# Front-loaded expert-row gathers spread over a second pool, and the engine split of the one-hot weight tables

A Trainium2 kernel in Tile, reviewed for correctness before it was run.

## The reference

~~~python
import math
import jax, jax.numpy as jnp
from jax import lax
import numpy as np
D_MODEL = 1024
BATCH = 1
SEQ = 1024
DEPTH = 1
CHUNK = 64
HEAD_DIM = 64
D_A = 384
HEADS_A = D_A // HEAD_DIM
D_B = 256
HEADS_B = D_B // HEAD_DIM
D_C = 384
HEADS_C = D_C // HEAD_DIM
D_MIX = D_A + D_B + D_C
IN_COLS = 2 * D_A + 3 * D_B + 2 * D_C
CONV_A_WIDTH = 31
CONV_B_WIDTH = 3
SG_BLOCK = 128
PEER_HEADS = 8
D_KEY = 256
N_KEYS = 128
N_EXPERTS = N_KEYS * N_KEYS
TOPK = 16
PEER_BLOCK = 128
PLE_DIM = 256
EPS = 1e-6
kernel_name = "hybrid_conv_sgmlp_peer_trunk"
def rmsnorm(x, g):
    xf = x.astype(jnp.float32)
    y = xf * lax.rsqrt(jnp.mean(xf * xf, axis=-1, keepdims=True) + EPS)
    return (y * g.astype(jnp.float32)).astype(x.dtype)
def group_layernorm(x, g, b, heads):
    shp = x.shape
    xf = x.astype(jnp.float32).reshape(shp[:-1] + (heads, shp[-1] // heads))
    m = jnp.mean(xf, axis=-1, keepdims=True)
    var = jnp.mean(jnp.square(xf - m), axis=-1, keepdims=True)
    y = ((xf - m) * lax.rsqrt(var + EPS)).reshape(shp)
    return (y * g.astype(jnp.float32) + b.astype(jnp.float32)).astype(x.dtype)
def causal_dwconv(x, w):
    k = w.shape[0]
    return lax.conv_general_dilated(
        x, w.astype(x.dtype)[:, None, :], window_strides=(1,), padding=[(k - 1, 0)],
        dimension_numbers=("NWC", "WIO", "NWC"), feature_group_count=x.shape[-1])
def conformer_conv(za, conv_w, conv_b, ln_g, ln_b):
    val, gate = jnp.split(za, 2, axis=-1)
    y = val * jax.nn.sigmoid(gate)
    y = causal_dwconv(y, conv_w) + conv_b.astype(y.dtype)
    y = group_layernorm(y, ln_g, ln_b, HEADS_A)
    return jax.nn.silu(y)
def short_gated_conv(zb, conv_w):
    bg, cg, xb = jnp.split(zb, 3, axis=-1)
    return bg * causal_dwconv(cg * xb, conv_w)
def spatial_gating(zc, ln_g, ln_b, w_s, b_s):
    u, v = jnp.split(zc, 2, axis=-1)
    bsz, s, _ = v.shape
    v = group_layernorm(v, ln_g, ln_b, HEADS_C)
    vb = v.reshape(bsz, s // SG_BLOCK, SG_BLOCK, HEADS_C, HEAD_DIM)
    pos = jnp.arange(SG_BLOCK)
    mask = (pos[None, :] // CHUNK) <= (pos[:, None] // CHUNK)
    ws = jnp.where(mask[None], w_s, 0).astype(v.dtype)
    mixed = jnp.einsum("hij,bnjhc->bnihc", ws, vb) + b_s.T.astype(v.dtype)[None, None, :, :, None]
    return u * mixed.reshape(bsz, s, D_C)
def peer(n, w_q, sub_keys, expert_u, expert_v):
    bsz, s, d = n.shape
    t = bsz * s
    nf = n.reshape(t, d)
    q = (nf @ w_q).reshape(t, PEER_HEADS, D_KEY)
    q1, q2 = q[..., : D_KEY // 2], q[..., D_KEY // 2:]
    s1 = jnp.einsum("thd,hkd->thk", q1, sub_keys[:, 0])
    s2 = jnp.einsum("thd,hkd->thk", q2, sub_keys[:, 1])
    v1, i1 = lax.top_k(s1, TOPK)
    v2, i2 = lax.top_k(s2, TOPK)
    cand = (v1[..., :, None] + v2[..., None, :]).reshape(t, PEER_HEADS, TOPK * TOPK)
    vals, ci = lax.top_k(cand, TOPK)
    e1 = jnp.take_along_axis(i1, ci // TOPK, axis=-1)
    e2 = jnp.take_along_axis(i2, ci % TOPK, axis=-1)
    idx = (e1 * N_KEYS + e2).reshape(t, PEER_HEADS * TOPK)
    gates = jax.nn.softmax(vals.astype(jnp.float32), axis=-1).astype(n.dtype)
    gates = gates.reshape(t, PEER_HEADS * TOPK)
    nblk = t // PEER_BLOCK
    def block(args):
        xb, ib, gb = args
        ug = expert_u[ib]
        act = jax.nn.gelu(jnp.einsum("td,tkd->tk", xb, ug)) * gb
        vg = expert_v[ib]
        return jnp.einsum("tk,tkd->td", act, vg)
    out = lax.map(block, (nf.reshape(nblk, PEER_BLOCK, d),
                          idx.reshape(nblk, PEER_BLOCK, PEER_HEADS * TOPK),
                          gates.reshape(nblk, PEER_BLOCK, PEER_HEADS * TOPK)))
    return out.reshape(bsz, s, d)
def setup_inputs(seed: int = 0) -> dict:
    key = jax.random.key(seed)
    ks = jax.random.split(key, 24)
    L, D = DEPTH, D_MODEL
    nrm = lambda k, shp, sc: jax.random.normal(k, shp, jnp.float32) * sc
    gain = lambda k, shp: 1.0 + 0.05 * jax.random.normal(k, shp, jnp.float32)
    return {
        "x": nrm(ks[0], (BATCH, SEQ, D), 1.0),
        "p": nrm(ks[1], (DEPTH, BATCH, SEQ, PLE_DIM), 1.0),
        "g_mix": gain(ks[2], (L, D)),
        "w_in": nrm(ks[3], (L, D, IN_COLS), D ** -0.5),
        "conv_a_w": nrm(ks[4], (L, CONV_A_WIDTH, D_A), CONV_A_WIDTH ** -0.5),
        "conv_a_b": nrm(ks[5], (L, D_A), 0.02),
        "ln_a_g": gain(ks[6], (L, D_A)),
        "ln_a_b": nrm(ks[7], (L, D_A), 0.02),
        "conv_b_w": nrm(ks[8], (L, CONV_B_WIDTH, D_B), CONV_B_WIDTH ** -0.5),
        "ln_c_g": gain(ks[9], (L, D_C)),
        "ln_c_b": nrm(ks[10], (L, D_C), 0.02),
        "w_s": nrm(ks[11], (L, HEADS_C, SG_BLOCK, SG_BLOCK), 0.5 * SG_BLOCK ** -0.5),
        "b_s": gain(ks[12], (L, HEADS_C, SG_BLOCK)),
        "w_out": nrm(ks[13], (L, D_MIX, D), D_MIX ** -0.5),
        "g_ffn": gain(ks[14], (L, D)),
        "w_q": nrm(ks[15], (L, D, PEER_HEADS * D_KEY), D ** -0.5),
        "sub_keys": nrm(ks[16], (L, PEER_HEADS, 2, N_KEYS, D_KEY // 2), (D_KEY // 2) ** -0.5),
        "expert_u": nrm(ks[17], (L, N_EXPERTS, D), D ** -0.5),
        "expert_v": nrm(ks[18], (L, N_EXPERTS, D), 0.1),
        "g_ple": gain(ks[19], (L, D)),
        "w_pe": nrm(ks[20], (L, PLE_DIM, D), PLE_DIM ** -0.5),
        "w_pg": nrm(ks[21], (L, D, D), D ** -0.5),
        "g_final": gain(ks[22], (D,)),
    }
def reference(x, p, g_mix, w_in, conv_a_w, conv_a_b, ln_a_g, ln_a_b, conv_b_w, ln_c_g, ln_c_b,
              w_s, b_s, w_out, g_ffn, w_q, sub_keys, expert_u, expert_v, g_ple, w_pe, w_pg,
              g_final):
    h = x
    for i in range(DEPTH):
        a = rmsnorm(h, g_mix[i])
        z = a @ w_in[i]
        za = z[..., : 2 * D_A]
        zb = z[..., 2 * D_A: 2 * D_A + 3 * D_B]
        zc = z[..., 2 * D_A + 3 * D_B:]
        ya = conformer_conv(za, conv_a_w[i], conv_a_b[i], ln_a_g[i], ln_a_b[i])
        yb = short_gated_conv(zb, conv_b_w[i])
        yc = spatial_gating(zc, ln_c_g[i], ln_c_b[i], w_s[i], b_s[i])
        h = h + jnp.concatenate([ya, yb, yc], axis=-1) @ w_out[i]
        h = h + peer(rmsnorm(h, g_ffn[i]), w_q[i], sub_keys[i], expert_u[i], expert_v[i])
        gate = jax.nn.sigmoid(rmsnorm(h, g_ple[i]) @ w_pg[i])
        h = h + (p[i] @ w_pe[i]) * gate
    return rmsnorm(h, g_final)
_drawn_inputs = setup_inputs
def setup_inputs(seed=0):
    import zlib
    import numpy as np
    out = dict(_drawn_inputs(seed))
    spreads = {}
    factors = {'conv_a_b': 4.803,
     'ln_a_g': 3.258,
     'ln_a_b': 8.0,
     'ln_c_g': 5.779,
     'ln_c_b': 23.134,
     'b_s': 2.678,
     'g_ffn': 6.657,
     'g_ple': 38.203}
    for name, (base, spread) in spreads.items():
        noise = np.random.default_rng([zlib.crc32(name.encode()), seed]).standard_normal(out[name].shape)
        drawn = base * np.exp(spread * noise) if base else spread * noise
        out[name] = __import__('jax').numpy.asarray(drawn.astype(out[name].dtype))
    for name, factor in factors.items():
        out[name] = (out[name] * factor).astype(out[name].dtype)
    return out
~~~

## The kernel before

This version passed the check below.

~~~python
from contextlib import ExitStack
import concourse.bass as bass
import concourse.tile as tile
from concourse import mybir
from concourse._compat import with_exitstack
from concourse.masks import make_identity
F32 = mybir.dt.float32
F32R = mybir.dt.float32r
BF = mybir.dt.bfloat16
I32 = mybir.dt.int32
U32 = mybir.dt.uint32
AF = mybir.ActivationFunctionType
OP = mybir.AluOpType
AX = mybir.AxisListType
P = 128
D = 1024
S = 1024
EPS = 1e-6
NEG = -3.4028234663852886e38
NH = 8
K = 16
@with_exitstack
def trunk(ctx: ExitStack, tc: tile.TileContext, x, pT, w_inF, w_inV, chan, ln_c, w_sT, b_s, w_out, g_row,
          w_q, skT, expert_u, expert_uT, expert_v, w_pe, w_pg, out):
    nc = tc.nc
    const = ctx.enter_context(tc.tile_pool(name="const", bufs=1))
    small = ctx.enter_context(tc.tile_pool(name="small", bufs=4))
    pick = ctx.enter_context(tc.tile_pool(name="pick", bufs=3))
    dram = ctx.enter_context(tc.tile_pool(name="dram", bufs=1, space=bass.MemoryType.DRAM))
    def row_const(pool, name, src, i, n):
        t = pool.tile([P, n], F32, name=name)
        nc.sync.dma_start(t, bass.AP(tensor=src.tensor, offset=src.offset + i * n, ap=[[0, P], [1, n]]))
        return t
    ident = const.tile([P, P], F32, name="ident")
    make_identity(nc, ident)
    half = const.tile([P, 8], F32, name="half")
    nc.vector.memset(half, -0.5)
    eps = const.tile([P, 1], F32, name="eps")
    nc.vector.memset(eps, EPS)
    ch = const.tile([P, chan.shape[1]], F32, name="ch")
    nc.sync.dma_start(ch, chan)
    o = 93
    conv_a_b, ln_a_g, ln_a_b = ch[:, o:o + 3], ch[:, o + 3:o + 6], ch[:, o + 6:o + 9]
    conv_b_w = ch[:, o + 9:o + 15]
    g_mix, g_ple = ch[:, o + 15:o + 23], ch[:, o + 23:o + 31]
    g_ffn = row_const(const, "g_ffn", g_row, 0, D)
    rB = const.tile([P, 8], F32, name="rB")
    UAT, GAT, RATE = 6, 6, 3
    TAB, MIX = "PAPA", "PVPV"
    FG, BG = 3, 5
    DENSE = (1, 2, 3, 4)
    MIXED = 0
    GATHER = (5, 6, 7)
    UE, WR = 1, 8
    NA = len(DENSE)
    TABLE = DENSE + (MIXED,)
    NT = len(TABLE)
    h1d = [dram.tile([P, D], F32, name=f"h1d{t}") for t in range(8)]
    h2d = {t: dram.tile([P, D], F32, name=f"h2d{t}") for t in GATHER}
    nTd = dram.tile([P, 8, NA * P], F32, name="nTd")
    TG = 32
    Wd = {t: dram.tile([P, P // TG, P, TG], F32, name=f"Wd{t}") for t in TABLE}
    SPLIT_IN, SPLIT_OUT, SPLIT_Q = (), (), (0,)
    CHUNKS = (3, 4, 5, 6, 7, 0, 1, 2)
    fctx = ExitStack()
    work = fctx.enter_context(tc.tile_pool(name="work", bufs=2))
    gath = fctx.enter_context(tc.tile_pool(name="gathF", bufs=FG))
    group = fctx.enter_context(tc.tile_pool(name="group", bufs=1))
    wstream = fctx.enter_context(tc.tile_pool(name="wstream", bufs=2))
    rowp = fctx.enter_context(tc.tile_pool(name="rowp", bufs=2))
    fconst = fctx.enter_context(tc.tile_pool(name="fconst", bufs=1))
    wbp = fctx.enter_context(tc.tile_pool(name="wbp", bufs=2))
    psum = fctx.enter_context(tc.tile_pool(name="psum", bufs=2, space=bass.MemoryType.PSUM))
    blk = fconst.tile([P, P], F32, name="blk")
    iota = fconst.tile([P, P], F32, name="iota")
    nc.gpsimd.iota(iota, pattern=[[1, P]], base=0, channel_multiplier=0, allow_small_or_imprecise_dtypes=True)
    iotaP = psum.tile([P, P], F32, name="iotaP", bufs=1)
    nc.vector.tensor_copy(iotaP, iota)
    nc.vector.memset(blk, 0.0)
    nc.vector.memset(blk[0:64, 0:64], 1.0 / 64)
    nc.vector.memset(blk[64:128, 64:128], 1.0 / 64)
    HB = 4
    iota16 = fconst.tile([P, K, HB * K], BF, name="iota16")
    nc.gpsimd.iota(iota16, pattern=[[1, K], [0, HB * K]], base=0, channel_multiplier=0,
                   allow_small_or_imprecise_dtypes=True)
    lnc = fconst.tile([P, 2, 384], F32, name="lnc")
    nc.sync.dma_start(lnc, bass.AP(tensor=ln_c.tensor, offset=ln_c.offset, ap=[[0, P], [384, 2], [1, 384]]))
    wsT = fconst.tile([P, 6, P], F32, name="wsT")
    nc.sync.dma_start(wsT, w_sT)
    nc.vector.memset(wsT[64:128, :, 0:64], 0.0)
    bs = fconst.tile([P, 3, P], F32, name="bs")
    for h in range(2):
        nc.sync.dma_start(bs[h * 64:h * 64 + 64],
                          bass.AP(tensor=b_s.tensor, offset=b_s.offset + h * P, ap=[[0, 64], [2 * P, 3], [1, P]]))
    halo_a = fconst.tile([P, 3, 30], F32, name="halo_a")
    nc.vector.memset(halo_a, 0.0)
    halo_b = fconst.tile([P, 2, 2], F32, name="halo_b")
    nc.vector.memset(halo_b, 0.0)
    def rms(h, junk, tag, r=None, eng=nc.vector):
        ss = small.tile([P, 2], F32, name="ss" + tag)
        nc.scalar.activation(junk, h, AF.Square, accum_out=ss[:, 0:1])
        eng.tensor_scalar(ss[:, 1:2], ss[:, 0:1], 1.0 / D, EPS, op0=OP.mult, op1=OP.add)
        if r is None:
            r = small.tile([P, 1], F32, name="r" + tag)
        nc.gpsimd.tensor_tensor(r, ss[:, 1:2], half[:, 0:1], op=OP.pow)
        return r
    def transpose_rows(dst, src, g=None, tag="mm"):
        for c0 in range(0, 8, 4):
            pt = psum.tile([P, 4, P], F32, name=tag)
            for c in range(4):
                nc.tensor.transpose(pt[:, c], src[:, (c0 + c) * P:(c0 + c + 1) * P], ident)
            if g is None:
                nc.scalar.copy(dst[:, c0:c0 + 4], pt)
            else:
                for c in range(4):
                    nc.scalar.activation(dst[:, c0 + c], pt[:, c], AF.Copy, scale=g[:, c0 + c:c0 + c + 1])
    def in_halves(full, parts, order=range(8)):
        T = full.shape[2]
        lie = [gath.tile([P, 4, T], F32R, name=n, bufs=b) for n, b in (("g", FG), ("g", FG), ("g", FG), ("hrow", 1))]
        hi = {c: lie[2 * (i // 4)][:, i % 4] for i, c in enumerate(order)}
        lo = {c: lie[2 * (i // 4) + 1][:, i % 4] for i, c in enumerate(order)}
        for p in parts:
            for c in order:
                nc.scalar.copy(hi[c][:, p], full[:, c, p])
                nc.gpsimd.tensor_tensor(lo[c][:, p], full[:, c, p], hi[c][:, p].bitcast(F32), op=OP.subtract)
        return [(hi[c], lo[c]) for c in range(8)]
    def weight_halves(*raws):
        w = wbp.tile([P, 2, 2, 8, P], F32R, name="st")
        for i, raw in enumerate(raws):
            nc.scalar.copy(w[:, 0, i], raw)
            nc.gpsimd.tensor_tensor(w[:, 1, i], raw, w[:, 0, i].bitcast(F32), op=OP.subtract)
        return w
    def add_up(out, a, b):
        order = CHUNKS
        steps = [(a[c][x_], b[c][y_]) for x_, y_ in ((0, 0), (0, 1), (1, 0)) for c in order]
        for i, (a_, b_) in enumerate(steps):
            nc.tensor.matmul(out, a_, b_, start=i == 0, stop=i == len(steps) - 1)
    picks, keys, weights, turn = {}, {}, {}, [0]
    def mix_in(t0, nt):
        T = nt * P
        aT = group.tile([P, 8, T], F32, name="aT")
        for t in range(nt):
            a = rowp.tile([P, D], F32, name="a")
            nc.sync.dma_start(a, x[(t0 + t) * P:(t0 + t + 1) * P])
            r = rms(a, rowp.tile([P, D], BF, name="junk1", bufs=1), "1")
            nc.scalar.activation(a, a, AF.Copy, scale=r)
            transpose_rows(aT[:, :, t * P:(t + 1) * P], a, g_mix, tag="z")
        if t0 in SPLIT_IN:
            aH = in_halves(aT, [slice(t * P, (t + 1) * P) for t in range(nt)])
        yT = group.tile([P, 8, T], F32, name="yT")
        def zchunks(*js):
            pz = psum.tile([P, 2, T], F32, name="z")
            if t0 in SPLIT_IN:
                raws = []
                turn[0] += 1
                for j in js:
                    raws.append(wstream.tile([P, 8, P], F32, name=("w1", "w3")[turn[0] % 2], bufs=2))
                    nc.sync.dma_start(raws[-1], w_inF[j])
                w = weight_halves(*raws)
                for i in range(len(js)):
                    add_up(pz[:, i], [(w[:, 0, i, c], w[:, 1, i, c]) for c in range(8)], aH)
                return [pz[:, i] for i in range(len(js))]
            for i, j in enumerate(js):
                w = wstream.tile([P, 8, P], F32, name="w1", bufs=2)
                nc.sync.dma_start(w, w_inF[j])
                for c in range(8):
                    nc.tensor.matmul(pz[:, i], w[:, c], aT[:, c], start=c == 0, stop=c == 7)
            return [pz[:, i] for i in range(len(js))]
        yas, accs = [], []
        for j in range(3):
            pg, pv = zchunks(3 + j, j)
            sg = work.tile([P, T], F32, name="sg")
            nc.scalar.activation(sg, pg, AF.Sigmoid)
            ya = work.tile([P, 30 + T], F32, name="ya", bufs=3)
            nc.scalar.copy(ya[:, 0:30], halo_a[:, j])
            nc.vector.tensor_mul(ya[:, 30:], pv, sg)
            nc.scalar.copy(halo_a[:, j], ya[:, T:T + 30])
            yas.append(ya)
        for j in range(3):
            acc = work.tile([P, T], F32, name="cacc", bufs=3)
            nc.scalar.activation(acc, yas[j][:, 0:T], AF.Identity, scale=ch[:, j * 31:j * 31 + 1],
                                 bias=conv_a_b[:, j:j + 1])
            accs.append(acc)
        for k in range(1, 31):
            for j in range(3):
                nc.vector.scalar_tensor_tensor(accs[j], yas[j][:, k:k + T], ch[:, j * 31 + k:j * 31 + k + 1],
                                               accs[j], op0=OP.mult, op1=OP.add)
        for j in range(2):
            pc, px = zchunks(8 + j, 10 + j)
            cg = work.tile([P, T], F32, name="sg")
            nc.scalar.copy(cg, pc)
            m = work.tile([P, 2 + T], F32, name="mb")
            nc.scalar.copy(m[:, 0:2], halo_b[:, j])
            nc.vector.tensor_mul(m[:, 2:], px, cg)
            nc.scalar.copy(halo_b[:, j], m[:, T:T + 2])
            acc = work.tile([P, T], F32, name="bacc")
            nc.scalar.activation(acc, m[:, 0:T], AF.Copy, scale=conv_b_w[:, j * 3:j * 3 + 1])
            for k in range(1, 3):
                nc.vector.scalar_tensor_tensor(acc, m[:, k:k + T], conv_b_w[:, j * 3 + k:j * 3 + k + 1], acc,
                                               op0=OP.mult, op1=OP.add)
            pb, = zchunks(6 + j)
            nc.vector.tensor_mul(yT[:, 3 + j], pb, acc)
        vn = group.tile([P, nt, 384], F32, name="vn")
        for ss in ((0, 1), (2,)) if t0 in SPLIT_IN else ():
            raws = []
            turn[0] += 1
            for s in ss:
                raws.append(wstream.tile([P, 8, P], F32, name=("w1", "w3")[turn[0] % 2], bufs=2))
                nc.sync.dma_start(raws[-1], w_inV[s])
            w, n = weight_halves(*raws), len(ss)
            wh, wl = [w[:, x_] if n == 2 else w[:, x_, 0:1].to_broadcast([P, 2, 8, P]) for x_ in range(2)]
            for t in range(nt):
                pv = psum.tile([P, 2, P], F32, name="z")
                p = slice(t * P, (t + 1) * P)
                add_up(pv, [(h_[:, p], l_[:, p]) for h_, l_ in aH], [(wh[:, :, c], wl[:, :, c]) for c in range(8)])
                nc.scalar.copy(vn[:, t, ss[0] * P:(ss[0] + n) * P].rearrange("p (a c) -> p a c", a=n), pv[:, 0:n])
        for s in () if t0 in SPLIT_IN else range(3):
            wv = wstream.tile([P, 8, P], F32, name="w1", bufs=2)
            nc.sync.dma_start(wv, w_inV[s])
            for t in range(nt):
                pv = psum.tile([P, 2, 64], F32, name="z")
                for c in range(8):
                    nc.tensor.matmul(pv, aT[:, c, t * P:(t + 1) * P], wv[:, c], start=c == 0, stop=c == 7)
                nc.scalar.copy(vn[:, t, s * P:s * P + P], pv.rearrange("p h c -> p (h c)"))
        for t in range(nt):
            st = small.tile([P, 4, 6], F32, name="st")
            vc = vn[:, t].rearrange("p (h c) -> p h c", h=6)
            nc.vector.tensor_reduce(st[:, 0], vc, axis=AX.X, op=OP.add)
            nc.vector.tensor_scalar(st[:, 1], st[:, 0], 1.0 / 64, None, op0=OP.mult)
            nc.vector.tensor_sub(vc, vc, st[:, 1, :, None].to_broadcast([P, 6, 64]))
            sq = work.tile([P, 6, 64], F32, name="vsq", bufs=1)
            nc.scalar.activation(sq, vc, AF.Square)
            nc.vector.tensor_reduce(st[:, 2], sq, axis=AX.X, op=OP.add)
            nc.vector.tensor_scalar(st[:, 3], st[:, 2], 1.0 / 64, EPS, op0=OP.mult, op1=OP.add)
            rv = small.tile([P, 6], F32, name="rv")
            nc.gpsimd.tensor_tensor(rv, st[:, 3], half[:, 0:6], op=OP.pow)
            nc.vector.tensor_mul(vc, vc, rv[:, :, None].to_broadcast([P, 6, 64]))
            nc.vector.tensor_mul(vn[:, t], vn[:, t], lnc[:, 0])
            nc.vector.tensor_add(vn[:, t], vn[:, t], lnc[:, 1])
        for js in ((0, 1), (2,)):
            for j, pu in zip(js, zchunks(*[12 + j for j in js])):
                u = work.tile([P, nt, P], F32, name="sg")
                nc.scalar.copy(u.rearrange("p a b -> p (a b)"), pu)
                pm = psum.tile([P, nt, P], F32, name="z")
                for t in range(nt):
                    for h in range(2):
                        hh = 2 * j + h
                        nc.tensor.matmul(pm[h * 64:h * 64 + 64, t], vn[:, t, hh * 64:hh * 64 + 64], wsT[:, hh],
                                         start=True, stop=True)
                mx = work.tile([P, nt, P], F32, name="bacc")
                nc.vector.tensor_add(mx, pm, bs[:, j:j + 1].to_broadcast([P, nt, P]))
                nc.vector.tensor_mul(yT[:, 5 + j].rearrange("p (a b) -> p a b", a=nt), mx, u)
        for j in range(3):
            acc = accs[j]
            pm = psum.tile([P, 2, T], F32, name="z")
            nc.tensor.matmul(pm[:, 0], blk, acc, start=True, stop=True)
            xc = work.tile([P, T], F32, name="xc")
            nc.vector.tensor_sub(xc, acc, pm[:, 0])
            sq = work.tile([P, T], F32, name="csq")
            nc.scalar.activation(sq, xc, AF.Square)
            nc.tensor.matmul(pm[:, 1], blk, sq, start=True, stop=True)
            rs = work.tile([P, T], F32, name="csq")
            nc.scalar.activation(rs, pm[:, 1], AF.Sqrt, bias=eps)
            nc.vector.reciprocal(rs, rs)
            nc.vector.tensor_mul(xc, xc, rs)
            nc.scalar.activation(yT[:, j], xc, AF.Silu, bias=ln_a_b[:, j:j + 1], scale=ln_a_g[:, j:j + 1])
        return yT
    def mix_out(t0, nt, yT):
        T = nt * P
        nT = group.tile([P, 8, T], F32, name="nT")
        hs = rowp.tile([P, nt, D], F32, name="h", bufs=1)
        nc.sync.dma_start(hs, x[t0 * P:(t0 + nt) * P].rearrange("(t p) d -> p t d", p=P))
        if t0 in SPLIT_OUT:
            yH = in_halves(yT, [slice(0, T)], CHUNKS)
        for s in range(0, 8, 2) if t0 in SPLIT_OUT else ():
            raws = []
            for i in range(2):
                raws.append(wstream.tile([P, 8, P], F32, name=("wo", "w3")[s // 2 % 2], bufs=2))
                nc.sync.dma_start(raws[-1], w_out[s + i])
            w = weight_halves(*raws)
            po = psum.tile([P, nt, 2 * P], F32, name="mm")
            for t in range(nt):
                p = slice(t * P, (t + 1) * P)
                add_up(po[:, t].rearrange("p (a c) -> p a c", a=2), [(h_[:, p], l_[:, p]) for h_, l_ in yH],
                       [(w[:, 0, :, c], w[:, 1, :, c]) for c in range(8)])
            h = hs[:, :, s * P:s * P + 2 * P]
            nc.vector.tensor_add(h, po, h)
            fill()
        for s in () if t0 in SPLIT_OUT else range(8):
            w = wstream.tile([P, 8, P], F32, name="wo", bufs=2)
            nc.sync.dma_start(w, w_out[s])
            po = psum.tile([P, nt, P], F32, name="mm")
            for t in range(nt):
                for c in range(8):
                    nc.tensor.matmul(po[:, t], yT[:, c, t * P:(t + 1) * P], w[:, c], start=c == 0, stop=c == 7)
            h = hs[:, :, s * P:s * P + P]
            nc.vector.tensor_add(h, po, h)
            fill()
        for t in range(nt):
            h = hs[:, t]
            nc.sync.dma_start(h1d[t0 + t], h)
            r = rms(h, rowp.tile([P, D], BF, name="junk2", bufs=1), "2", rB[:, t0 + t:t0 + t + 1])
            nc.vector.scalar_tensor_tensor(h, h, r, g_ffn, op0=OP.mult, op1=OP.mult)
            transpose_rows(nT[:, :, t * P:(t + 1) * P], h)
        own = [t for t in range(nt) if t0 + t in DENSE]
        if own:
            a0 = DENSE.index(t0 + own[0]) * P
            nc.sync.dma_start(nTd[:, :, a0:a0 + len(own) * P], nT[:, :, own[0] * P:(own[-1] + 1) * P])
        if t0 in SPLIT_Q:
            return in_halves(nT, [slice(t * P, (t + 1) * P) for t in range(nt)])
        return nT
    def choose(t0, nt, nT):
        T = nt * P
        top = []
        for t in range(nt):
            tv = work.tile([P, 2, NH, K], F32, name="tv")
            ti = work.tile([P, 2, NH, K], U32, name="ti")
            top.append((tv, ti))
        for h in range(NH):
            pq = psum.tile([P, 2, T], F32, name="mm")
            sk = wstream.tile([P, 2, P], F32, name="sk", bufs=2)
            nc.sync.dma_start(sk, skT[:, 2 * h:2 * h + 2])
            if t0 in SPLIT_Q:
                raws = []
                for side in range(2):
                    raws.append(wstream.tile([P, 8, P], F32, name=("w3", "wo")[h % 2], bufs=2))
                    nc.sync.dma_start(raws[-1], w_q[2 * h + side])
                w = weight_halves(*raws)
                for side in range(2):
                    add_up(pq[:, side], [(w[:, 0, side, c], w[:, 1, side, c]) for c in range(8)], nT)
            for side in () if t0 in SPLIT_Q else range(2):
                w = wstream.tile([P, 8, P], F32, name="w3", bufs=2)
                nc.sync.dma_start(w, w_q[2 * h + side])
                for c in range(8):
                    nc.tensor.matmul(pq[:, side], w[:, c], nT[:, c], start=c == 0, stop=c == 7)
            q = work.tile([P, 2, T], F32, name="q", bufs=1)
            nc.scalar.copy(q, pq)
            ps = psum.tile([P, nt, 2, P], F32, name="mm")
            s = work.tile([P, nt, 2, P], F32, name="s")
            for t in range(nt):
                for side in range(2):
                    nc.tensor.matmul(ps[:, t, side], q[:, side, t * P:(t + 1) * P], sk[:, side],
                                     start=True, stop=True)
            nc.scalar.copy(s, ps)
            for t in range(nt):
                tv, ti = top[t]
                for side in range(2):
                    top16(tv[:, side, h], ti[:, side, h], s[:, t, side])
            fill()
        for t in range(nt):
            picks[t0 + t] = select(t0 + t, *top[t])
    filler = []
    def fill():
        for _ in range(RATE):
            while filler:
                if next(filler[0], None) is None:
                    filler.pop(0)
                    continue
                break
    def top16(v, i, s):
        nc.vector.max(v[:, 0:8], s)
        nc.vector.max_index(i[:, 0:8], v[:, 0:8], s)
        s2 = work.tile([P, s.shape[1]], F32, name="s2", bufs=4)
        nc.vector.match_replace(s2, v[:, 0:8], s, NEG)
        nc.vector.max(v[:, 8:16], s2)
        nc.vector.max_index(i[:, 8:16], v[:, 8:16], s2)
    def select(t, tv, ti):
        cand = work.tile([P, NH, 80], F32, name="cand", bufs=1)
        v1, v2 = tv[:, 0], tv[:, 1]
        nc.vector.tensor_add(cand[:, :, 0:16], v1[:, :, 0:1].to_broadcast([P, NH, 16]), v2)
        nc.vector.tensor_add(cand[:, :, 16:72].rearrange("p h (i j) -> p h i j", i=7),
                             v1[:, :, 1:8, None].to_broadcast([P, NH, 7, 8]),
                             v2[:, :, None, 0:8].to_broadcast([P, NH, 7, 8]))
        nc.vector.tensor_add(cand[:, :, 72:80], v1[:, :, 8:16], v2[:, :, 0:1].to_broadcast([P, NH, 8]))
        vals = work.tile([P, NH, K], F32, name="vals")
        pos = work.tile([P, NH, K], U32, name="pos")
        for h in range(NH):
            top16(vals[:, h], pos[:, h], cand[:, h])
        f = work.tile([P, 5, NH * K], BF, name="pf")
        p_ = pos.rearrange("p h k -> p (h k)")
        sh = work.tile([P, NH * K], U32, name="sh")
        nc.vector.tensor_scalar(sh, p_, 3, None, op0=OP.logical_shift_right)
        nc.vector.tensor_copy(f[:, 0], p_)
        nc.vector.tensor_scalar(f[:, 1], sh, -1.0, 0.0, op0=OP.add, op1=OP.max)
        nc.vector.scalar_tensor_tensor(f[:, 1], f[:, 0], -64.0, f[:, 1], op0=OP.add, op1=OP.max)
        ib = work.tile([P, 2, NH * K], BF, name="ib")
        nc.vector.tensor_copy(ib[:, 0], f[:, 1])
        nc.vector.tensor_scalar(f[:, 2], f[:, 1], 8.0, 8.0, op0=OP.mult, op1=OP.add)
        nc.vector.scalar_tensor_tensor(f[:, 2], f[:, 1], 64.0, f[:, 2], op0=OP.add, op1=OP.min)
        nc.vector.tensor_scalar(f[:, 3], f[:, 1], 0.0, 8.0, op0=OP.is_equal, op1=OP.mult)
        nc.vector.tensor_sub(f[:, 4], f[:, 0], f[:, 2])
        nc.vector.tensor_add(ib[:, 1], f[:, 4], f[:, 3])
        own = work if t in GATHER else wbp
        e = own.tile([P, 2, NH * K], F32, name="e", bufs=2 if t in GATHER else 5)
        for side in range(2):
            for h0 in range(0, NH, HB):
                c = slice(h0 * K, (h0 + HB) * K)
                tb = work.tile([P, K, HB, K], BF, name="tb", bufs=1)
                nc.scalar.copy(tb, ti[:, side, h0:h0 + HB].rearrange("p h i -> p i h")[:, :, :, None]
                               .to_broadcast([P, K, HB, K]))
                oh = work.tile([P, K, HB * K], BF, name="oh", bufs=2)
                nc.vector.tensor_tensor(oh, iota16, ib[:, side, None, c].to_broadcast([P, K, HB * K]), op=OP.is_equal)
                nc.vector.tensor_tensor(oh, oh, tb.rearrange("p i h k -> p i (h k)"), op=OP.mult)
                for w in (8, 4, 2):
                    nc.vector.tensor_add(oh[:, 0:w], oh[:, 0:w], oh[:, w:2 * w])
                nc.vector.tensor_add(e[:, side, c], oh[:, 0], oh[:, 1])
        own = wbp if t in DENSE else pick
        gate = own.tile([P, NH, K], F32, name="gate", bufs=4 if t in DENSE else 3)
        nc.vector.tensor_sub(gate, vals, vals[:, :, 0:1].to_broadcast([P, NH, K]))
        nc.scalar.activation(gate, gate, AF.Exp)
        gs = small.tile([P, 2, NH], F32, name="gs")
        nc.vector.tensor_reduce(gs[:, 0], gate, axis=AX.X, op=OP.add)
        nc.vector.reciprocal(gs[:, 1], gs[:, 0])
        nc.vector.tensor_mul(gate, gate, gs[:, 1, :, None].to_broadcast([P, NH, K]))
        gate = gate.rearrange("p h k -> p (h k)")
        keys[t] = e
        if t in DENSE:
            return None, gate
        idx = pick.tile([P, NH * K], I32, name="idx")
        nc.vector.scalar_tensor_tensor(idx, e[:, 0], 128.0, e[:, 1], op0=OP.mult, op1=OP.add)
        return idx, gate
    def gate_table(t):
        e, gate = keys[t], weights.get(t, picks[t][1])
        gT = wbp.tile([P, P], F32, name="gT", bufs=1)
        eT = wbp.tile([P, 2, P], F32, name="eT", bufs=1)
        pe = psum.tile([P, 4, P], F32, name="gt", bufs=3)
        nc.tensor.transpose(pe[:, 0], gate, ident)
        for side in range(2):
            nc.tensor.transpose(pe[:, 1 + side], e[:, side], ident)
        nc.scalar.copy(gT, pe[:, 0])
        mT = wbp.tile([P, P], F32, name="mT", bufs=1)
        nc.scalar.activation(mT, pe[:, 0], AF.Copy, scale=-1.0)
        nc.scalar.copy(eT, pe[:, 1:3])
        for g in range(P // TG):
            st = wbp.tile([P, P, TG], F32, name="st")
            for q in range(0, TG, 4):
                c = g * TG + q
                oh1 = wbp.tile([P, 4, P], F32, name="oh1", bufs=2)
                nc.vector.tensor_tensor(oh1, iotaP[:, None, :].to_broadcast([P, 4, P]),
                                        eT[:, 0, c:c + 4, None].to_broadcast([P, 4, P]), op=OP.is_equal)
                oh2 = wbp.tile([P, 4, P], F32, name="oh2", bufs=2)
                for k in range(4):
                    k2, gk = eT[:, 1, c + k:c + k + 1], gT[:, c + k:c + k + 1]
                    who = (MIX if t == MIXED else TAB)[k]
                    if who == "P":
                        nc.gpsimd.tensor_scalar(oh2[:, k], iota, k2, gk, op0=OP.is_equal, op1=OP.mult)
                    elif who == "V":
                        nc.vector.tensor_scalar(oh2[:, k], iotaP, k2, gk, op0=OP.is_equal, op1=OP.mult)
                    else:
                        nc.scalar.activation(oh2[:, k], iota, AF.Square, scale=-1.0, bias=k2)
                        nc.scalar.activation(oh2[:, k], oh2[:, k], AF.Relu, bias=gk, scale=mT[:, c + k:c + k + 1])
                pw = psum.tile([P, P, 4], F32, name="gt", bufs=3)
                for k in range(4):
                    nc.tensor.matmul(pw[:, :, k], oh2[:, k], oh1[:, k], start=True, stop=True)
                nc.scalar.copy(st[:, :, q:q + 4], pw)
                if q % 8:
                    yield True
            nc.sync.dma_start(Wd[t][:, g], st)
    def dense():
        T = NA * P
        NG = 4
        nT = []
        nh = dhold.tile([P, 8, T], F32R, name="nh", bufs=1)
        nl = dhold.tile([P, 8, T], F32R, name="nl", bufs=1)
        for c in range(8):
            raw = da.tile([P, T], F32, name="ah" if c % 2 else "al")
            nc.sync.dma_start(raw, nTd[:, c])
            nc.scalar.copy(nh[:, c], raw)
            nc.vector.tensor_sub(nl[:, c], raw, nh[:, c].bitcast(F32))
        vraw, a_s, ws, ms = {}, {}, {}, {}
        def u_stage(b):
            if b % NG == 0:
                w = dw.tile([P, T // TG, NG, TG], F32, name="w")
                for i, t in enumerate(DENSE):
                    nc.sync.dma_start(w[:, i * (P // TG):(i + 1) * (P // TG)], Wd[t][:, :, b:b + NG])
                ws[b // NG] = w
                wm = dm.tile([P, P // TG, NG, TG], F32, name="wm")
                nc.sync.dma_start(wm, Wd[MIXED][:, :, b:b + NG])
                wm = wm.rearrange("p g n t -> p n g t")
                mh = dm.tile([P, NG, P], F32R, name="mh")
                mh_ = mh.rearrange("p n (g t) -> p n g t", t=TG)
                nc.scalar.copy(mh_, wm)
                ml = dm.tile([P, NG, P], F32R, name="ml")
                nc.gpsimd.tensor_tensor(ml.rearrange("p n (g t) -> p n g t", t=TG), wm, mh_.bitcast(F32),
                                        op=OP.subtract)
                ms[b // NG] = mh, ml
            u = du.tile([P, 8, P], F32, name="u")
            nc.sync.dma_start(u, expert_uT[b])
            uh = du.tile([P, 8, P], F32R, name="uh")
            nc.scalar.copy(uh, u)
            ul = du.tile([P, 8, P], F32R, name="ul")
            nc.gpsimd.tensor_tensor(ul, u, uh.bitcast(F32), op=OP.subtract)
            v = dv.tile([P, D], F32, name="v")
            nc.sync.dma_start(v, expert_v[b * P:(b + 1) * P])
            for s in range(2):
                vh = dv.tile([P, 512], F32R, name="vh", bufs=NG * 2 + 1)
                nc.scalar.copy(vh, v[:, s * 512:s * 512 + 512])
                vl = dv.tile([P, 512], F32R, name="vl", bufs=NG * 2 + 1)
                nc.gpsimd.tensor_tensor(vl, v[:, s * 512:s * 512 + 512], vh.bitcast(F32), op=OP.subtract)
                vraw[b, s] = vh, vl
            ph = psum.tile([P, T], F32, name="z")
            for c in range(8):
                nc.tensor.matmul(ph, uh[:, c], nh[:, c], start=c == 0, stop=False)
                nc.tensor.matmul(ph, uh[:, c], nl[:, c], start=False, stop=False)
                nc.tensor.matmul(ph, ul[:, c], nh[:, c], start=False, stop=c == 7)
            nc.scalar.activation(ph, ph, AF.Gelu_apprx_tanh)
            wv = ws[b // NG][:, :, b % NG]
            nc.vector.tensor_mul(ph.rearrange("p (g t) -> p g t", t=TG), ph.rearrange("p (g t) -> p g t", t=TG), wv)
            ah = da.tile([P, T], F32R, name="ah")
            nc.scalar.copy(ah, ph)
            al = da.tile([P, T], F32R, name="al")
            nc.vector.tensor_sub(al, ph, ah.bitcast(F32))
            a_s[b] = ah, al
        def v_stage(g):
            order = [(s, t) for s in range(2) for t in range(NT)]
            if g == P // NG - 1:
                order.sort(key=lambda st: st[1])
            for s, t in order:
                po = psum.tile([P, 512], F32, name="mm")
                for i in range(NG):
                    b = g * NG + i
                    ah, al = a_s[b] if t < NA else [m[:, i] for m in ms[g]]
                    vh, vl = vraw[b, s]
                    c = slice(t * P, (t + 1) * P) if t < NA else slice(0, P)
                    nc.tensor.matmul(po, ah[:, c], vh, start=i == 0, stop=False)
                    nc.tensor.matmul(po, ah[:, c], vl, start=False, stop=False)
                    nc.tensor.matmul(po, al[:, c], vh, start=False, stop=i == NG - 1)
                o_ = accA[:, t, s * 512:s * 512 + 512]
                nc.vector.tensor_add(o_, po, o_)
        NB = P
        for b in range(NG):
            u_stage(b)
        for g in range(NB // NG):
            if g + 1 < NB // NG:
                u_stage(NG * (g + 1))
            v_stage(g)
            if g + 1 < NB // NG:
                for i in range(1, NG):
                    u_stage(NG * (g + 1) + i)
    KB = 32
    acts, ns = {}, {}
    def u_step(t, b, front=False):
        idx, gate = picks[t]
        if (t, front) not in ns:
            h = gath.tile([P, D], F32, name="hrow", bufs=1)
            nc.sync.dma_start(h, h1d[t])
            n = h if front else psumG.tile([P, D], F32, name="nP")
            nc.scalar.activation(n, h, AF.Copy, scale=rB[:, t:t + 1])
            nc.vector.tensor_mul(n, n, g_ffn)
            ns[t, front] = n
        dots = small.tile([P, KB], F32, name="dots", bufs=2)
        for k in range(b * KB, (b + 1) * KB):
            ug = gath.tile([P, D], F32, name="g")
            nc.gpsimd.indirect_dma_start(out=ug, out_offset=None, in_=expert_u,
                                         in_offset=bass.IndirectOffsetOnAxis(ap=idx[:, k:k + 1], axis=0))
            nc.vector.scalar_tensor_tensor(ug, ug, 1.0, ns[t, front], op0=OP.mult, op1=OP.mult,
                                           accum_out=dots[:, k - b * KB:k - b * KB + 1])
        if t == MIXED:
            if b == 0:
                weights[t] = pick.tile([P, P], F32, name="wm", bufs=1)
            act = weights[t][:, b * KB:(b + 1) * KB]
        else:
            act = small.tile([P, KB], F32, name="act", bufs=4)
        nc.scalar.activation(act, dots, AF.Gelu_apprx_tanh)
        nc.gpsimd.tensor_tensor(act, act, gate[:, b * KB:(b + 1) * KB], op=OP.mult)
        acts[t, b] = act
    def experts(tiles):
        steps = [(t, b) for t in tiles for b in range(P // KB)]
        accs = {}
        def v_step(t, b):
            idx, gate = picks[t]
            if b == 0:
                h = gath.tile([P, D], F32, name="hrow", bufs=1)
                nc.sync.dma_start(h, h1d[t])
                acc = psumG.tile([P, D], F32, name="accP")
                nc.scalar.copy(acc, h)
                accs[t] = acc
            acc, act = accs[t], acts.pop((t, b))
            for k in range(KB):
                vg = gath.tile([P, D], F32, name="g")
                kk = b * KB + k
                nc.gpsimd.indirect_dma_start(out=vg, out_offset=None, in_=expert_v,
                                             in_offset=bass.IndirectOffsetOnAxis(ap=idx[:, kk:kk + 1], axis=0))
                nc.vector.scalar_tensor_tensor(acc, vg, act[:, k:k + 1], acc, op0=OP.mult, op1=OP.add)
            if b == P // KB - 1:
                h = gath.tile([P, D], F32, name="hrow", bufs=1)
                nc.scalar.copy(h, acc)
                if t == GATHER[-1]:
                    return h
                nc.sync.dma_start(h2d[t], h)
        prev = None
        for st in steps:
            if st not in acts:
                u_step(*st)
            if prev is not None:
                v_step(*prev)
            prev = st
        return v_step(*prev)
    def back_in(t, h):
        a = rows.tile([P, D], F32, name="a")
        r = rms(h, a, "1", eng=nc.gpsimd)
        nc.scalar.activation(a, h, AF.Copy, scale=r)
        hi = rows.tile([P, 8, P], F32R, name="nTh")
        lo = rows.tile([P, 8, P], F32R, name="nTl")
        for c0 in range(0, 8, 4):
            pt = psum.tile([P, 4, P], F32, name="z")
            for c in range(4):
                nc.tensor.transpose(pt[:, c], a[:, (c0 + c) * P:(c0 + c + 1) * P], ident)
            nc.scalar.copy(hi[:, c0:c0 + 4], pt)
            nc.vector.tensor_sub(lo[:, c0:c0 + 4], pt, hi[:, c0:c0 + 4].bitcast(F32))
        return hi, lo
    def back_out(t, h, nT):
        pr = bk.tile([P, 2, P], F32, name="pT")
        nc.sync.dma_start(pr, pT[:, :, t * P:(t + 1) * P])
        ph = bk.tile([P, 2, P], F32R, name="pTh")
        nc.scalar.copy(ph, pr)
        pl = bk.tile([P, 2, P], F32R, name="pTl")
        nc.gpsimd.tensor_tensor(pl, pr, ph.bitcast(F32), op=OP.subtract)
        def product(s, a, w):
            po = psum.tile([P, 512], F32, name="mm")
            n = len(w[0])
            for c in range(n):
                for i, (x_, y_) in enumerate(((0, 0), (1, 0), (0, 1))):
                    nc.tensor.matmul(po, a[x_][:, c], w[s][c][y_], start=c == i == 0, stop=c == n - 1 and i == 2)
            return po
        for s in range(2):
            pg = product(s, nT, wpg)
            sg = bk.tile([P, 512], F32, name="sg")
            nc.scalar.activation(sg, pg, AF.Sigmoid)
            pe = product(s, (ph, pl), wpe)
            nc.vector.tensor_mul(sg, pe, sg)
            hs = h[:, s * 512:s * 512 + 512]
            nc.vector.tensor_add(hs, hs, sg)
        o_ = bk.tile([P, D], F32, name="o", bufs=1)
        r = rms(h, o_, "2", eng=nc.gpsimd)
        nc.vector.scalar_tensor_tensor(o_, h, r, g_final, op0=OP.mult, op1=OP.mult)
        nc.sync.dma_start(out[t * P:(t + 1) * P], o_)
    def finish(t0, nt, nT):
        choose(t0, nt, nT)
        if t0 == UAT:
            for b in range(P // KB):
                u_step(MIXED, b, True)
        filler.extend(gate_table(t0 + t) for t in range(nt) if t0 + t in DENSE)
        if t0 == GAT:
            filler.append(gate_table(MIXED))
    waits = []
    for t0, nt in ((0, 2), (2, 2), (4, 2), (6, 2)):
        yT = mix_in(t0, nt)
        while waits:
            finish(*waits.pop())
        waits.append((t0, nt, mix_out(t0, nt, yT)))
        if t0 < 0:
            finish(*waits.pop())
    finish(*waits.pop())
    while filler:
        fill()
    for b in range(UE):
        u_step(GATHER[0], b, True)
    fctx.close()
    psumG = ctx.enter_context(tc.tile_pool(name="psumG", bufs=1, space=bass.MemoryType.PSUM, reuse_waits="tile"))
    psum = ctx.enter_context(tc.tile_pool(name="psum2", bufs=2, space=bass.MemoryType.PSUM, reuse_waits="tile"))
    hold = ctx.enter_context(tc.tile_pool(name="hold", bufs=1, reuse_waits="tile"))
    gath = ctx.enter_context(tc.tile_pool(name="gath", bufs=BG, reuse_waits="tile"))
    accA = hold.tile([P, NT, D], F32, name="accA")
    for i, t in enumerate(TABLE):
        nc.sync.dma_start(accA[:, i], h1d[t])
    dctx = ExitStack()
    dhold = dctx.enter_context(tc.tile_pool(name="dhold", bufs=1, reuse_waits="tile"))
    du = dctx.enter_context(tc.tile_pool(name="du", bufs=2, reuse_waits="tile"))
    dw = dctx.enter_context(tc.tile_pool(name="dw", bufs=2, reuse_waits="tile"))
    da = dctx.enter_context(tc.tile_pool(name="da", bufs=5, reuse_waits="tile"))
    dv = dctx.enter_context(tc.tile_pool(name="dv", bufs=2, reuse_waits="tile"))
    dm = dctx.enter_context(tc.tile_pool(name="dm", bufs=2, reuse_waits="tile"))
    dense()
    dctx.close()
    h_last = experts(GATHER)
    rows = ctx.enter_context(tc.tile_pool(name="rows", bufs=2, reuse_waits="tile"))
    wraw = ctx.enter_context(tc.tile_pool(name="wraw", bufs=WR, reuse_waits="tile"))
    wfirst = ctx.enter_context(tc.tile_pool(name="wfirst", bufs=1, reuse_waits="tile"))
    bk = ctx.enter_context(tc.tile_pool(name="bk", bufs=2, reuse_waits="tile"))
    def back_weight(pool, name, src, g=None):
        raw = wraw.tile([P, 512], F32, name="wr")
        nc.sync.dma_start(raw, src)
        hi = pool.tile([P, 512], F32R, name=name + "h", bufs=1)
        lo = pool.tile([P, 512], F32R, name=name + "l", bufs=1)
        if g is not None:
            nc.scalar.activation(raw, raw, AF.Copy, scale=g)
        nc.scalar.copy(hi, raw)
        nc.gpsimd.tensor_tensor(lo, raw, hi.bitcast(F32), op=OP.subtract)
        return hi, lo
    wpg = [[back_weight((wfirst, bk)[s], f"wpg{s}{c}", w_pg[s, :, c], g_ple[:, c:c + 1]) for c in range(8)] for s in range(2)]
    wpe = [[back_weight(bk, f"wpe{s}{c}", w_pe[:, c, s * 512:s * 512 + 512]) for c in range(2)] for s in range(2)]
    g_final = row_const(bk, "g_final", g_row, 1, D)
    prev = None
    for t in TABLE + GATHER:
        if t in TABLE:
            h = accA[:, TABLE.index(t)]
        elif t == GATHER[-1]:
            h = h_last
        else:
            h = bk.tile([P, D], F32, name="hb")
            nc.sync.dma_start(h, h2d[t])
        nT = back_in(t, h)
        if prev:
            back_out(*prev)
        prev = t, h, nT
    back_out(*prev)
def kernel(x, p, g_mix, w_in, conv_a_w, conv_a_b, ln_a_g, ln_a_b, conv_b_w, ln_c_g, ln_c_b, w_s, b_s, w_out,
           g_ffn, w_q, sub_keys, expert_u, expert_v, g_ple, w_pe, w_pg, g_final):
    import numpy as np
    import concourse.bacc as bacc
    from concourse.bass_utils import run_bass_kernel_spmd
    def col(a, n):
        a = a.reshape(-1, n, P)
        return a.transpose(2, 1, 0).reshape(P, -1)
    wi = w_in[0].reshape(8, P, 2304)
    arrays = {
        "x": x[0],
        "pT": p[0, 0].T.reshape(2, P, S).transpose(1, 0, 2),
        "w_inF": wi[:, :, :1920].reshape(8, P, 15, P).transpose(2, 1, 0, 3),
        "w_inV": wi[:, :, 1920:].reshape(8, P, 3, P).transpose(2, 1, 0, 3),
        "chan": np.concatenate([col(conv_a_w[0], 3), col(conv_a_b[0], 3), col(ln_a_g[0], 3), col(ln_a_b[0], 3),
                                col(conv_b_w[0], 2), col(g_mix[0], 8), col(g_ple[0], 8)], axis=1),
        "ln_c": np.stack([ln_c_g[0], ln_c_b[0]]),
        "w_sT": w_s[0].transpose(2, 0, 1),
        "b_s": b_s[0],
        "w_out": w_out[0].reshape(8, P, 8, P).transpose(2, 1, 0, 3),
        "g_row": np.stack([g_ffn[0], g_final]),
        "w_q": w_q[0].reshape(8, P, 16, P).transpose(2, 1, 0, 3),
        "skT": sub_keys[0].transpose(3, 0, 1, 2).reshape(P, 16, P),
        "expert_u": expert_u[0],
        "expert_uT": expert_u[0].reshape(P, P, 8, P).transpose(0, 3, 2, 1),
        "expert_v": expert_v[0],
        "w_pe": w_pe[0].reshape(2, P, D).transpose(1, 0, 2),
        "w_pg": w_pg[0].reshape(8, P, 2, 512).transpose(2, 1, 0, 3),
    }
    arrays = {k: np.ascontiguousarray(v) for k, v in arrays.items()}
    nc = bacc.Bacc("TRN2", target_bir_lowering=False, num_devices=1)
    args = [nc.dram_tensor(k, a.shape, mybir.dt.from_np(a.dtype), kind="ExternalInput").ap()
            for k, a in arrays.items()]
    out = nc.dram_tensor("out", (S, D), F32, kind="ExternalOutput").ap()
    with tile.TileContext(nc, schedule_with_timeline_sim=True) as tc:
        trunk(tc, *args, out)
    r = run_bass_kernel_spmd(nc, [arrays], core_ids=[0])
    return r.results[0]["out"].reshape(1, S, D)
~~~

## The change

The gathers that `u_step` runs during the front phase are limited by the three `g` slots. Every third row now lands in the `w1` weight-stream slots, which are idle once the last `mix_in` has finished, so up to five gathers can be in flight. The `MIX` string is also rebalanced from `PVPV` to `PAVP`. That moves part of the mixed tile's one-hot construction off VectorE, which is busy with the dot products, and onto ScalarE.

~~~diff
--- before.py
+++ after.py
@@ -45,9 +45,10 @@
     g_mix, g_ple = ch[:, o + 15:o + 23], ch[:, o + 23:o + 31]
     g_ffn = row_const(const, "g_ffn", g_row, 0, D)
     rB = const.tile([P, 8], F32, name="rB")
     UAT, GAT, RATE = 6, 6, 3
-    TAB, MIX = "PAPA", "PVPV"
+    ROWS = ("g", "g", "w1")
+    TAB, MIX = "PAPA", "PAVP"
     FG, BG = 3, 5
     DENSE = (1, 2, 3, 4)
     MIXED = 0
     GATHER = (5, 6, 7)
@@ -549,9 +550,10 @@
             nc.vector.tensor_mul(n, n, g_ffn)
             ns[t, front] = n
         dots = small.tile([P, KB], F32, name="dots", bufs=2)
         for k in range(b * KB, (b + 1) * KB):
-            ug = gath.tile([P, D], F32, name="g")
+            tag = ROWS[k % len(ROWS)] if front else "g"
+            ug = gath.tile([P, D], F32, name="g") if tag == "g" else wstream.tile([P, D], F32, name=tag, bufs=2)
             nc.gpsimd.indirect_dma_start(out=ug, out_offset=None, in_=expert_u,
                                          in_offset=bass.IndirectOffsetOnAxis(ap=idx[:, k:k + 1], axis=0))
             nc.vector.scalar_tensor_tensor(ug, ug, 1.0, ns[t, front], op0=OP.mult, op1=OP.mult,
                                            accum_out=dots[:, k - b * KB:k - b * KB + 1])
~~~

## The check

The check is the build for the chip, then a run in the instruction-level simulator with its race detector on. The run must end, and the outputs must be finite and agree with the reference within bounds. The ways it can end:

A. it passes
B. a data race: two accesses to the same memory (SBUF, PSUM or DRAM) that nothing orders, a PSUM bank conflict among them
C. a semaphore race: a wait that different increments can meet, or an increment or clear that is not ordered with a wait and can change what the wait sees
D. deadlock or hang: instructions wait on each other for ever, whether the build finds the cycle, the simulator stops, or the run times out
E. NaN or inf turns up in an output or on the way
F. wrong values: finite, but they differ from the reference by more than the check allows
G. a read of memory that was never written or still holds another tile's data, or an access out of bounds
H. the build refuses the kernel: no space, an operand or instruction that the hardware rules do not allow, or a check of the builder such as low-precision accumulation
I. the chip stops the program with an error

## The review, before the run

**Slots and space.** `wstream.tile([P, D], F32, name=tag, bufs=2)` asks for 1024 × 4 = 4096 bytes per partition. The existing `w1` tile, `[P, 8, P]` F32, has the same size and the same `bufs=2`, so the pool does not grow. `SPLIT_IN` is empty, so `w1` is used only by the unsplit branches of `mix_in`. All eight `w_inF`/`w_inV` passes of t0 = 6 come earlier in the code than `finish` for t0 = 6.

**Lifetime.** `front=True` occurs only in `u_step(MIXED, b, True)` and in the `UE` call before `fctx.close()`. Later calls take `tag = "g"` and never touch the closed `wstream`. The name `wstream` is not rebound.

**Ordering and deadlock.** Each gathered row has one writer, `indirect_dma_start`, and one reader, the in-place `scalar_tensor_tensor`. The row is then free. No row waits on a later one, so neither two `w1` slots nor three `g` slots can form a cycle. Tile orders reuse of `w1` after the weight matmuls, and later pools over that memory wait on its release as they already do for `g`. The `dots` column index `k - b * KB` is unchanged and covers all 32 columns. `ROWS[k % 3]` is a valid index.

**Table operands.** `oh2` already had slices written by Pool and ScalarE under `TAB = "PAPA"`. Under `PAVP` three engines write disjoint slices. Pool reads `iota` in SBUF and VectorE reads `iotaP` in PSUM, so no operand rule is broken. `gT`, `mT` and `eT` are filled for every table.

**Numerics of the "A" branch.** This place deserves the least trust. The branch computes `Square` with `scale=-1.0, bias=k2`, giving d² with d = k2 − j. It then applies `Relu` with `bias=gk, scale=mT[...]`, where `mT` is −gate. By the ACTIVATE formula on the Trainium skill's page "ScalarE: Activation LUTs", the result is relu(g − g·d²). For g ≥ 0 this is g at d = 0 and 0 at every other integer, which is the wanted weighted one-hot. It therefore needs a non-negative weight.

The dense tiles meet that need, because their `gate` is a softmax. The mixed tile does not. `gate_table` reads `weights.get(t, picks[t][1])`, and by the time `gate_table(MIXED)` runs, `u_step` has filled `weights[0]`. It did so with `nc.scalar.activation(act, dots, AF.Gelu_apprx_tanh)` times the softmax gate. GELU is negative for negative dot products.

For g < 0 the branch gives relu(−|g|) = 0 at the match, so the true term is lost. At distance d it gives |g|(d² − 1), which is positive and grows with distance. The old `PVPV` used only `is_equal` followed by `mult`, which is right for either sign.

**Size of the error.** `MIX[1] == "A"` hits token columns c + 1 of every group of four, which is 32 of the 128 tokens of tile 0 (output rows 1, 5, …, 125). `g_ffn` is near 6.66 and `expert_u` has spread 1/32 over 1024 terms, so the dots have a spread near 6.7. About 17% of the 128 picks, roughly 22 per token, should fall in (−3, 0).

Take gelu = −0.1 and gate = 1/16, so g ≈ −0.006. At d = 30 the table holds about +5.6 instead of 0, and at d = 64 about +25. One such pick puts spurious weights on nearly all 128 experts of its e1 block. With `expert_v` entries of spread 0.1, each adds about 10 per output element, and 22 of them come to tens, while h is of order one. The final RMSNorm rescales these rows but cannot restore their direction. Nothing reaches inf, since d² ≤ 16129 and |g| is at most about 0.17.

**Unchanged and safe.** The `Wd` stores and loads, the `v_stage` matmul flags, the PSUM tags and the back phase are not touched.

Chances: A 4%, B 2%, C 1%, D 2%, E 1%, F 87%, G 1%, H 2%, I 0%.

Forecast: F

## The result

The version gave wrong values.

~~~text
output 0 (1, 1024, 1024): relative error 2.460e-01 (under 2e-2 is asked for); farthest at (0, 29, 890): -3.37371563911438 for 3.2783043384552
~~~

## Why

The fault lies in `TAB, MIX = "PAPA", "PAVP"`, which sends the second of every four mixed-tile columns into the ScalarE branch of `gate_table`. That branch builds a weighted one-hot in two steps. The first is `AF.Square, scale=-1.0, bias=k2`, which gives d² with d = k2 − j. The second is `AF.Relu, bias=gk, scale=mT[:, c + k:c + k + 1]`, where `mT` holds −g. The result is relu(g − g·d²).

For g ≥ 0 this is g at d = 0 and 0 at every other integer. For g < 0 it is relu(−|g| + |g|·d²). That is 0 at the match, 0 at d = ±1, and |g|(d² − 1) further out. The true negative term is lost, and large positive weights appear on experts that were never picked.

Whether g can be negative depends on the tile. `gate_table` takes `weights.get(t, picks[t][1])`. A tile in `DENSE` has no entry in `weights`, so it gets the softmax gate, which is never negative. For tile 0, `finish` runs `u_step(MIXED, b, True)` over every b before it appends `gate_table(MIXED)`. By then `weights[0]` holds `Gelu_apprx_tanh` of the dot products times the gate, and GELU is negative for negative inputs.

The reported element fits. Row 29 lies in tile 0 and 29 = 28 + 1, so it is g = 0, q = 28, k = 1, and `MIX[1]` is "A". The rows this branch can damage are those of tile 0 that are 1 modulo 4, which makes 32 of 1024.

The size fits as well. The final RMSNorm gives every row nearly the same norm. If 32 rows lose their direction entirely and the rest are right, an L2 relative error would be about sqrt(2 · 32 / 1024) = 0.25. The tool reports 2.460e-01. The tool's formula for that figure is not printed, so this is agreement rather than proof. The flipped sign at the reported element, -3.37 for 3.28, also suits a row of the right scale and the wrong direction.

No repair is shown. The smallest one is to keep "A" out of `MIX`, for example by restoring `"PVPV"` and leaving `ROWS` in place (not run in that combination). The "P" and "V" branches use `is_equal` and then `mult`, which holds for either sign. This cures the fault rather than hiding it, because the wrong values are no longer computed. If ScalarE must share the work, it should build the one-hot with a positive constant, relu(1 − d²), and multiply by g afterwards (not run).

The `ROWS` change appears to have nothing to do with it. The `w1` slot has the same 4096 bytes per partition and the same `bufs=2`, and each row is gathered and then read by one instruction. The result was wrong values, with no race or stale read reported. The two edits were never run apart, so their separation rests on the code, on row 29 and on the size of the error.

The evidence does not show the other wrong rows, nor the sign or size of any entry of `weights[0]`.

## On a chip

Yes, this would give wrong rows on a chip too: the Trainium skill's page "ScalarE: Activation LUTs" gives ACTIVATE as func(scale · in + bias), and with a negative weight that formula itself yields relu(|g|(d² − 1)). It is an arithmetic fault with no dependence on timing or on the checker; no chip run is shown.

## The review in hindsight

The forecast was right. The deciding step was to ask what the ScalarE branch requires of its weight and then to see who supplies it: "It therefore needs a non-negative weight", followed by "The mixed tile does not." Working out relu(g − g·d²) for both signs, then following `weights.get(t, picks[t][1])` back to `Gelu_apprx_tanh` in `u_step`, settled the letter.

The review also named output rows 1, 5, …, 125. Row 29, which the tool reports, is one of them. It predicted that the RMSNorm would keep the scale of those rows but not their direction, and that nothing would reach inf; the finite, sign-flipped value fits both.

It closed the more conspicuous `w1` edit with slot sizes and lifetimes. Its count there, "All eight", is wrong: each `mix_in` loads 15 `w_inF` slices and 3 `w_inV` slices into `w1`. The order it argued from holds, since all of them come before `finish` for t0 = 6. One step was left out: the overall relative error could have been estimated beforehand from 32 damaged rows of 1024, at about 0.25.

## What to carry to other kernels

When work moves between engines by way of a selector, check that each branch computes the same function over the whole range of its inputs, not only over the range it served before. A one-hot made as relu(g − g·d²) equals `is_equal` times g only for g ≥ 0; for negative g it loses the match and grows with distance. Trace the operand to its producer for each caller, since here the dense tiles pass softmax gates and the mixed tile passes GELU products.
